# A change to a kernel

A Trainium2 kernel in raw Bass. Each change is traced through the code before it is run; then its result is given, and at the end why.

## The inputs

From the reference program:

~~~python
D_MODEL = 2048
BATCH = 1
SEQ = 256
DEPTH = 2
CHUNK = 64
Q_BLOCK = 128
HEAD_DIM = 128
EPS = 1e-6
A_HEADS = 6
A_DIM = A_HEADS * HEAD_DIM
B_HEADS = 6
B_Q_LORA = 512
B_KV_LORA = 256
B_NOPE = 128
B_ROPE = 64
B_V = 128
B_DIM = B_HEADS * B_V
ROPE_THETA = 10000.0
C_HEADS = 4
C_QK = 64
C_V = 2 * C_QK
C_DIM = C_HEADS * C_V
REL_BUCKETS = 32
REL_MAX_DIST = 128
D_MIX = A_DIM + B_DIM + C_DIM
IN_SIZES = (A_DIM, A_DIM, A_DIM, A_HEADS, A_DIM,
            B_Q_LORA, B_KV_LORA, B_ROPE, B_DIM,
            2 * C_HEADS * C_QK, 2 * C_HEADS * C_QK, C_DIM, C_DIM)
IN_OFFSETS = tuple(int(v) for v in np.cumsum(IN_SIZES)[:-1])
N_IN = int(sum(IN_SIZES))
DEPTH_2 = 1
RW_HEADS = 16
RW_HEAD_DIM = 64
RW_WIDTH = RW_HEADS * RW_HEAD_DIM
RW_DECAY_RANK = 64
RW_ICL_RANK = 64
RW_GATE_RANK = 160
RW_GN_EPS = 64e-5
RW_SPLITS = (RW_WIDTH, RW_WIDTH, RW_WIDTH, RW_DECAY_RANK, RW_ICL_RANK, RW_GATE_RANK)
RW_IN = 3 * RW_WIDTH + RW_DECAY_RANK + RW_ICL_RANK + RW_GATE_RANK
def setup_inputs(seed=0):
    out = dict(first_inputs(seed))
    for name, value in second_inputs(seed + 1).items():
        if name != "x":
            out[name + "_2"] = value
    return out
def setup_inputs(seed=0):
    import zlib
    import numpy as np
    out = dict(_drawn_inputs(seed))
    spreads = {}
    factors = {'mla_q_norm_g': 6.771,
     'mla_kv_norm_g': 5.353,
     'diff_subln_g': 3.464,
     'w_decay_up_2': 4.476,
     'k_k_2': 18.993,
     'ln_x_w_2': 26.055,
     'ln_x_b_2': 27.071,
     'kv_norm_g_2': 6.901,
     'norm_ffn_g_2': 13.223,
     'norm_final_g_2': 8.069}
    for name, (base, spread) in spreads.items():
        noise = np.random.default_rng([zlib.crc32(name.encode()), seed]).standard_normal(out[name].shape)
        drawn = base * np.exp(spread * noise) if base else spread * noise
        out[name] = __import__('jax').numpy.asarray(drawn.astype(out[name].dtype))
    for name, factor in factors.items():
        out[name] = (out[name] * factor).astype(out[name].dtype)
    return out
~~~

## The kernel

This version passes the check below. Parts that the changes do not touch are left out, as marked.

~~~python
import math
from contextlib import ExitStack
import numpy as np
import concourse.bass as bass
from concourse import mybir
F32 = mybir.dt.float32
U32 = mybir.dt.uint32
F32R = mybir.dt.float32r
ALU = mybir.AluOpType
ACT = mybir.ActivationFunctionType
AX = mybir.AxisListType
P = 128
D_MODEL = 2048
SEQ = 256
DEPTH = 2
TB = SEQ // P
DT = D_MODEL // P
# ... lines 18 to 22 left out
MISC = 0
# ... lines 24 to 27 left out
N_FEATURE_MAJOR = 43
N_PROJ = 53
# ... lines 30 to 35 left out
RING = 4
GROUP = 8
QUARTER = 4
SLOT = DT * P
BIAS_J = 383
BIAS_PITCH = 384
SA_HEADS = 16
BIAS_HEADS = C_HEADS + SA_HEADS
KEYS = 3 * P
# ... lines 45 to 57 left out
def split(K, act, dve, src, hi, lo, chunks, ready=None):
    def rounds():
        for i, c in enumerate(chunks):
            if ready:
                ready(act, i)
            K.nc.scalar.activation(hi[:, c, :], src[:, c, :], ACT.Copy).then_inc(K.s_hi_x, 1)
    def rests():
# ... lines 65 to 70 left out
def rms_norm(K, gain, out, halves=True, squares=None):
    nc, xT, rs = K.nc, K.xT, K.rs
    sq = K.mix if squares is None else squares
    with nc.Block() as block:
        @block.scalar
        def _(act):
# ... lines 77 to 80 left out
            if halves:
                split(K, act, None, out, K.xh, K.xl, QUADS, lambda e, i: e.wait_ge(K.s_h, 4 * i + 4))[0]()
# ... lines 83 to 102 left out
def ring_groups(eng, lo, hi, body):
    first = min(hi, -(-max(lo, 1) // GROUP) * GROUP)
    for tile in range(lo, first):
        body(tile % GROUP, tile // GROUP)
    full = (hi - first) // GROUP
    if full >= 2:
        with eng.Fori(first // GROUP, first // GROUP + full) as group:
            for slot in range(GROUP):
                body(slot, group)
    else:
        full = 0
    for tile in range(first + full * GROUP, hi):
        body(tile % GROUP, tile // GROUP)
def raw_ready(eng, K, g):
    eng.wait_ge(K.arrived[g % RING], 16 * (g // RING + 1))
def stream_weights(K, sp, source, lo, hi):
    def load(slot, group):
        if not (isinstance(group, int) and group * GROUP + slot < RING):
            sp.wait_ge(K.raw_used, group * GROUP + slot - RING + 1)
        sp.dma_start(K.ring[:, slot % RING, :], source(group * GROUP + slot)).then_inc(K.arrived[slot % RING], 16)
    ring_groups(sp, lo, hi, load)
def round_weights(K, act, slot, group, raws):
    act.wait_ge(K.arrived[slot % RING], (group * (GROUP // RING) + slot // RING + 1) * 16)
    for q in range(4):
        n = (group * GROUP + slot - raws) * 4 + q
        if not (isinstance(n, int) and n < 4):
            act.wait_ge(K.quarters_used, n - 3)
        cols = slice(q * QUARTER * P, (q + 1) * QUARTER * P)
        K.nc.scalar.activation(K.wh[:, q, :], K.ring[:, slot % RING, cols], ACT.Copy).then_inc(K.rounded, 1)
def rest_weights(K, dve, slot, group, raws):
    for q in range(4):
        n = (group * GROUP + slot - raws) * 4 + q
        dve.wait_ge(K.rounded, n + 1)
        cols = slice(q * QUARTER * P, (q + 1) * QUARTER * P)
        K.nc.vector.tensor_tensor(K.wl[:, q, :], K.ring[:, slot % RING, cols], K.wh[:, q, :].bitcast(F32), ALU.subtract)\
# ... lines 138 to 144 stand in the diff
        for b in range(QUARTER):
# ... lines 146 to 172 stand in the diff
        dst = out[:, bass.ds(group * GROUP + slot, 1), :].rearrange("p o t -> p (o t)")
        if parity == 0:
            K.nc.scalar.activation(dst, K.ps[slot][:, 0:SEQ], ACT.Copy).then_inc(K.evacuated[0], 1)
        else:
            K.nc.vector.tensor_copy(dst, K.ps[slot][:, 0:SEQ]).then_inc(K.evacuated[1], 1)
    def tile(slot, group):
        (rest_weights if parity else round_weights)(K, eng, slot, group, 0)
        if slot:
# ... lines 181 to 187 stand in the diff
        self.K, self.eng, self.name = K, eng, name
    def __call__(self, instruction):
        self.K.steps[self.name] = self.K.steps.get(self.name, 0) + 1
        instruction.then_inc(self.K.sems[self.name], 1)
        self.eng.wait_ge(self.K.sems[self.name], self.K.steps[self.name])
def latent_projections(K):
    nc, feat, hT, mix, rs, ps, ring = K.nc, K.feat, K.up, K.mix, K.rs, K.ps, K.ring
# ... lines 195 to 206 left out
    with nc.Block() as block:
# ... lines 208 to 211 left out
        def _(act):
# ... lines 213 to 224 left out
            nc.scalar.activation(K.fw[fr, 0, :], K.fw[fr, 0, :], ACT.Ln, bias=K.one[fr, 0:1]).then_inc(K.s_fln, 1)
            act.wait_ge(K.s_lamsum, 1)
            nc.scalar.activation(K.lam[:, 0:2], ps[5][:, 256:258], ACT.Exp).then_inc(K.s_lamexp, 1)
            for n in range(0, N_OUT, 2):
                act.wait_ge(K.s_up, n + 1)
                nc.scalar.activation(out_tile(n), ps[n % 4][:, 0:SEQ], ACT.Copy).then_inc(K.s_up_out[0], 1)
# ... lines 231 to 233 left out
        def _(dve):
            link = Chain(K, dve, 'dve_self')
            nc.vector.tensor_scalar(fg, fg, lv[fr, V_FORGET:V_FORGET + 1], None, ALU.add).then_inc(K.s_fbias, 1)
# ... lines 237 to 259 left out
            for i in range(4):
                dve.wait_ge(K.s_rot, i + 1)
                turned, x = (ps[4][:, 0:SEQ], hT[:, 6 + i, :]) if i < 3 else (ps[5][:, 0:SEQ], ps[6][:, 0:SEQ])
                dst = hT[:, 6 + i, :] if i < 3 else feat[:, MISC, :]
                link(nc.vector.tensor_tensor(K.rope, turned, sin, ALU.mult))
                link(nc.vector.tensor_tensor(K.rope2, x, cos, ALU.mult))
                nc.vector.tensor_tensor(dst, K.rope2, K.rope, ALU.add).then_inc(K.s_rope, 1)
# ... lines 267 to 316 left out
def attention(K, jobs, prologue=None):
    nc, ps = K.nc, K.ps
    maps = [(j, m) for j, job in enumerate(jobs) for m in job["maps"]]
    first_map = [next(i for i, (k, _) in enumerate(maps) if k == j) for j in range(len(jobs))]
    of_job = lambda j: range(first_map[j], first_map[j] + len(jobs[j]["maps"]))
    M, J = len(maps), len(jobs)
# ... lines 323 to 325 left out
    with nc.Block() as block:
        @block.sync
        def _(sp):
            for job in [jobs[j] for j in range(J) if jobs[j]["bias"] is not None]:
# ... lines 330 to 332 left out
                for qb, cols, nk in parts:
                    src = bass.AP(K.toeplitz.tensor, job["bias"] * P * BIAS_PITCH + (SEQ - 1 - P * qb),
                                  [[BIAS_PITCH - 1, P], [1, nk]])
                    sp.dma_start(K.biasb[:, n % 2, cols], src).then_inc(K.s_biasld[n % 2], 16)
# ... lines 337 to 341 left out
                nc.gpsimd.tensor_tensor(K.biasb[:, n % 2, :], K.biasb[:, n % 2, :], job["mask"], ALU.add)\
                    .then_inc(K.s_bias, 1)
        @block.tensor
        def _(pe):
            def scores(m):
# ... lines 347 to 349 left out
                for qb, cols, nk in parts:
                    pr = mp["products"](qb * P, nk)
# ... lines 352 to 354 left out
            def turn(j):
                pe.wait_ge(K.s_probs, j + 1)
                if j >= 2:
                    pe.wait_ge(K.s_turned_out, j - 1)
                p = K.prob[:, of_job(j)[0] % NB, :]
                for i in range(3):
                    last = nc.tensor.transpose(ps[4 + j % 2][:, i * P:(i + 1) * P], p[:, i * P:(i + 1) * P], K.ident)
                last.then_inc(K.s_turned, 1)
            def values(j):
# ... lines 364 to 366 left out
                if j >= 2:
                    pe.wait_ge(K.s_heads, j - 1)
                pt = K.probT[:, j % 2, :]
# ... lines 370 to 380 stand in the diff
                if j >= 1:
                    values(j - 1)
        @block.scalar
        def _(act):
            def exps(m):
                scale = maps[m][1]["scale"]
# ... lines 387 to 407 left out
        def _(dve):
# ... lines 409 to 411 left out
            def add_and_max(m):
# ... lines 413 to 418 left out
                add = mp["additive"]
# ... lines 420 to 447 left out
            def head(j):
                job = jobs[j]
                dve.wait_ge(K.s_values, j + 1)
                src = ps[6 + j % 2][job["rows"], 0:SEQ]
                if job["gate"] is None:
                    nc.vector.tensor_copy(job["out"], src).then_inc(K.s_heads, 1)
                else:
                    nc.vector.tensor_tensor(job["out"], src, job["gate"], ALU.mult).then_inc(K.s_heads, 1)
# ... lines 456 to 466 left out
    feat, hT = K.feat, K.up
# ... lines 468 to 475 left out
        jobs.append(dict(maps=[dict(products=products, scale=SCALE_A, additive=K.causal, bias=None)], bias=None,
                         v=lambda kb, h=h: feat[:, AV + h, kb * P:(kb + 1) * P],
                         out=K.mix[:, h, :], gate=feat[:, GATE + h, :], rows=slice(0, P)))
# ... lines 479 to 483 left out
        jobs.append(dict(maps=[dict(products=products, scale=SCALE_B, additive=K.chunk, bias=None)], bias=None,
                         v=lambda kb, h=h: K.vB[:, h, kb * P:(kb + 1) * P],
                         out=K.mix[:, A_HEADS + h, :], gate=feat[:, GATE + A_HEADS + h, :], rows=slice(0, P)))
# ... lines 487 to 493 left out
        jobs.append(dict(maps=maps, bias=h, bias_no=h, mask=K.chunk,
                         v=lambda kb, h=h: feat[:, CV + h, kb * P:(kb + 1) * P],
                         out=K.mix[:, A_HEADS + B_HEADS + h, :], gate=None, rows=slice(0, P)))
    return jobs
def differential_norm(K):
    nc, mix, feat = K.nc, K.mix, K.feat
# ... lines 500 to 561 left out
RR, RK_, RV = 0, 8, 16
# ... lines 563 to 566 left out
BONUS, RG, KKT = 35, 43, 51
# ... lines 568 to 579 left out
CHUNK = 64
N_CHUNKS = SEQ // CHUNK
PAIRS = 8
DECAY = math.exp(-0.5)
TAKEN = -3e38
C_N, C_L, C_NT, C_AK = (C_ROT + P * i for i in range(4))
C_R = C_AK + P
# ... lines 587 to 592 left out
PEER_HEADS, PEER_KEYS, PEER_TOPK = 8, 128, 16
# ... lines 594 to 596 left out
    nc, feat, mix, rs, ps, ring, vec = K.nc, K.feat, K.mix, K.rs, K.ps, K.ring, K.vec
    acc, work = K.scor[:, 0, :], K.scor[:, 1, :]
# ... lines 599 to 687 left out
    feat, mix = K.feat, K.mix
# ... lines 689 to 693 left out
        jobs.append(dict(maps=[dict(products=products, scale=SCALE_C, additive=K.biasb[:, h % 2, :], bias=h)],
                         bias=C_HEADS + h, bias_no=h, mask=K.selmask,
                         v=lambda kb, h=h: feat[:, RG + h // 2, kb * P + 64 * (h % 2):kb * P + 64 * (h % 2) + 64],
                         out=feat[half, SQ + h // 2, :], gate=None, rows=half))
    return jobs
def time_mix_prepare(K):
    nc, feat, mix, ps, ring, vec = K.nc, K.feat, K.mix, K.ps, K.ring, K.vec
    T = feat[:, BONUS:BONUS + 8, :]
    R, KX, V = (feat[:, i:i + 8, :] for i in (RR, RK_, RV))
    KKX, A, LW = feat[:, KKT:KKT + 8, :], mix[:, 8:16, :], mix[:, 0:8, :]
# ... lines 704 to 706 left out
    def head_sums(pe, src, bank, done):
# ... lines 708 to 710 left out
        last.then_inc(done, 1)
    K.head_sums = head_sums
    with nc.Block() as block:
# ... lines 714 to 772 left out
        def _(act):
# ... lines 774 to 794 left out
            nc.scalar.activation(LW, LW, ACT.Exp, scale=-1.0).then_inc(K.s_exps, 1)
        @block.tensor
        def _(pe):
# ... lines 798 to 825 left out
            pe.wait_ge(K.s_rk, 1)
            pe.wait_ge(K.s_lora_a, 16)
            pe.wait_ge(K.s_lora_g, 8)
# ... lines 829 to 896 stand in the diff
                at = bass.ds(chunk * CHUNK, CHUNK)
                for dst, src in ((keys, feat[:, KKT:KKT + 8, at]), (adds, mix[:, 8:16, at])):
# ... lines 899 to 949 stand in the diff
    quads = lambda x: x.rearrange("p (n two) t -> p n (two t)", two=2)
    with nc.Block() as block:
        @block.tensor
        def _(pe):
            K.head_sums(pe, Y, 0, K.s_means)
# ... lines 955 to 957 left out
        def _(act):
            act.wait_ge(K.s_centred, 1)
            nc.scalar.activation(T1, Y, ACT.Square).then_inc(K.s_sq2, 1)
            act.wait_ge(K.s_means, 2)
            for n in range(4):
                last = nc.scalar.activation(quads(T2)[:, n, :], ps[4 + n][:, :], ACT.Sqrt, bias=K.gneps[:, 0:1],
                                            scale=1.0 / 64)
# ... lines 965 to 983 left out
def branches(K):
    nc, feat, mix, ps = K.nc, K.feat, K.mix, K.ps
# ... lines 986 to 988 left out
    with nc.Block() as block:
# ... lines 990 to 993 left out
        def _(pe):
            for j in range(DT):
                for o in range(3):
# ... lines 997 to 1003 left out
                    else:
                        for r in range(2):
                            tile_products(K, pe, *pos(j, o), RAWS, ps[bank + r][:, 0:SEQ], K.yh, K.yl,
                                          quarters=range(2 * r, 2 * r + 2))
        @block.scalar
        def _(act):
            for src, at in sources:
                nc.scalar.activation(K.yh[:, at, :], src, ACT.Copy).then_inc(K.s_hi_x, 1)
# ... lines 1012 to 1021 left out
        def _(dve):
            link = Chain(K, dve, 'dve_self')
            def merge(j):
# ... lines 1025 to 1030 left out
                nc.vector.tensor_tensor(mix[:, j, :], K.merge[:, 0, :], K.merge[:, 1, :], ALU.add).then_inc(K.s_merged, 1)
# ... lines 1032 to 1044 left out
def expert_queries(K):
    nc, feat, mix, ps, ring = K.nc, K.feat, K.mix, K.ps, K.ring
    S, X, H = feat[:, 16:32, :], feat[:, 32:48, :], mix
    RAWS = 4
    pos = lambda n: ((QUERY + n) % GROUP, (QUERY + n) // GROUP)
    tok = lambda t: t.rearrange("p a b -> p (a b)").rearrange("p (tb d) -> p tb d", tb=TB)
    with nc.Block() as block:
# ... lines 1052 to 1086 left out
        def _(act):
            def copy(n):
                tile_done(K, act, *pos(n), RAWS)
                nc.scalar.activation(feat[:, n, :], ps[n % 4][:, 0:SEQ], ACT.Copy).then_inc(K.s_queries, 1)
# ... lines 1091 to 1110 left out
    nc, feat = K.nc, K.feat
    S = feat[:, 16:32, :].rearrange("p a b -> p (a b)").rearrange("p (g n) -> p g n", n=P)
    cand = feat[:, 0:16, :].rearrange("p a b -> p (a b)").rearrange("p (g n) -> p g n", n=256)
    G = TB * PEER_HEADS
# ... lines 1115 to 1174 left out
def expert_rows(K, table, use, rows):
    nc, ring = K.nc, K.rowbuf
    GROUPS = SLOTS // ROWS
# ... lines 1178 to 1221 left out
def experts(K, peer_u, peer_v):
    nc, feat, mix, ring = K.nc, K.feat, K.mix, K.rowbuf
    tok = lambda t: t.rearrange("p a b -> p (a b)").rearrange("p (tb d) -> p tb d", tb=TB)
    X, H = tok(feat[:, 32:48, :]), tok(mix)
# ... lines 1226 to 1228 left out
    def add(dve, slot, col, tb):
# ... lines 1230 to 1242 left out
def final_norm(K, d_gain, out):
    nc, feat, mix, ring = K.nc, K.feat, K.mix, K.ring
    X = feat[:, 32:48, :].rearrange("p a b -> p (a b)").rearrange("p (tb d) -> p tb d", tb=TB)
    with nc.Block() as block:
        @block.sync
        def _(sp):
            sp.dma_start(ring[:, 0, :], d_gain.partition_broadcast(P)).then_inc(K.s_gain, 16)
            for tb in range(TB):
                sp.wait_ge(K.s_normed, tb + 1)
                sp.dma_start(out[tb * P:(tb + 1) * P, :], X[:, tb, :]).then_inc(K.s_stores, 16)
            sp.wait_ge(K.s_stores, 16 * TB)
# ... lines 1254 to 1269 left out
class Kernel:
    pass
# ... lines 1272 to 1308 left out
def clear(K, sems):
    for name in [n for n in K.steps if any(K.sems[n] is s for s in sems)]:
        del K.steps[name]
    with K.nc.Block() as block:
        @block.gpsimd
        def _(pool):
            for s in sems:
                pool.sem_clear(s)
def build(nc, d_const, d_x, rel_bias_t, onehot, d_vec, w_first, w_second, d_const2, d_vec2, d_gain1, peer_u, peer_v, d_gain2,
          out):
    K = Kernel()
    K.nc = nc
    with ExitStack() as ctx:
        def sb(name, shape, dt=F32):
            return ctx.enter_context(nc.sbuf_tensor(name, shape, dt))
        names = K.sems = {}
        K.steps = {}
        def sem(name):
            names[name] = ctx.enter_context(nc.semaphore(name))
            return names[name]
        K.d_const, K.d_x = d_const, d_x
        K.toeplitz = nc.dram_tensor("toeplitz", [BIAS_HEADS, P, BIAS_PITCH], F32, kind="Internal").ap()
        K.xT = sb("xT", [P, DT, SEQ])
        at = nc.sbuf_base
        K.arena = sb("arena", [P, 2 * RING * SLOT])
        K.ring = K.arena[:, 0:RING * SLOT].rearrange("p (s n) -> p s n", s=RING)
        K.rowbuf = K.arena[:, :].rearrange("p (s n) -> p s n", s=ROWS)
        K.up = K.arena[:, RING * SLOT:].rearrange("p (c t) -> p c t", t=SEQ)
        K.xh = nc.alloc_sbuf_tensor_at("xh", [P, DT, SEQ], F32R, offset=at + 4 * RING * SLOT)
        K.xl = nc.alloc_sbuf_tensor_at("xl", [P, DT, SEQ], F32R, offset=at + 4 * (RING * SLOT + DT * SEQ))
        at = nc.sbuf_base
        K.feat = sb("feat", [P, N_FEAT, SEQ])
# ... lines 1341 to 1353 stand in the diff
        K.onesrow = sb("onesrow", [P, SEQ])
        K.vec = sb("vec", [P, N_VEC2])
        K.eps = sb("eps", [P, 1])
        K.gneps = sb("gneps", [P, 1])
        K.selmask = sb("selmask", [P, KEYS])[:, :]
        K.iwt = sb("iwt", [P, 16])[:, :]
        K.top8 = sb("top8", [P, 16])[:, :]
        K.chunkdecay = sb("chunkdecay", [P, 32])[:, :]
        K.nowdecay = sb("nowdecay", [P, 8])
        K.numbers = sb("numbers", [P, 2 * ROWS], U32)
        K.identr = sb("identr", [P, P], F32R)
        K.fsum = sb("fsum", [P, 4])
        K.gsum = sb("gsum", [P, 16])[:, :]
        K.one = sb("one", [P, 1])
        K.lam = sb("lam", [P, 8])
        K.rmax = sb("rmax", [P, 64])
        K.nmax = sb("nmax", [P, 64])
        K.lsum = sb("lsum", [P, 64])
        free = K.xT[:, :, :].rearrange("p a b -> p (a b)")
        K.topv, K.topif = free[:, 0:512], free[:, 512:1024]
        K.topi = free[:, 1024:1536].bitcast(U32)
        K.best, K.gate, K.act = free[:, 1536:1792], free[:, 1792:2048], free[:, 2048:2304]
        K.besti, K.eid = free[:, 2304:2560].bitcast(U32), free[:, 2560:2816].bitcast(U32)
        K.half = free[:, 2816:3328].rearrange("p (c n) -> p c n", c=2)
        K.ab = free[:, 3328:3840].bitcast(U32).rearrange("p (c n) -> p c n", c=2)
# ... lines 1379 to 1384 stand in the diff
        K.relb = K.scor[0:32, 0, 0:BIAS_HEADS]
        K.oneh = K.prob[0:32, 0:2, :]
        K.ident = K.const[:, C_IDENT:C_IDENT + P]
        K.ones = K.const[:, C_ONES:C_ONES + P]
        K.ones64 = K.const[:, C_ONES64:C_ONES64 + P]
        K.rot = K.const[:, C_ROT:C_ROT + P]
        K.dup = K.const[:, C_DUP:C_DUP + P]
        K.duprot = K.const[:, C_DUPROT:C_DUPROT + P]
        K.causal = K.const[:, C_CAUSAL:C_CAUSAL + KEYS]
        K.chunk = K.const[:, C_CHUNK:C_CHUNK + KEYS]
        K.ps = [ctx.enter_context(nc.psum_tensor(f"ps{i}", [P, 512], F32)) for i in range(8)]
        K.s_const = sem("s_const")
        K.s_x = sem("s_x")
        K.s_line = sem("s_line")
        K.s_linep = sem("s_linep")
        K.s_vec = sem("s_vec")
        K.s_squares = sem("s_squares")
        K.s_sums = sem("s_sums")
        K.s_root = sem("s_root")
        K.s_partial = sem("s_partial")
        K.s_h = sem("s_h")
        K.raw_used = sem("raw_used")
        K.rounded = sem("rounded")
        K.rests = sem("rests")
        K.quarters_used = sem("quarters_used")
        K.s_hi_x = sem("s_hi_x")
        K.s_lo_x = sem("s_lo_x")
        K.s_identr = sem("s_identr")
        K.s_lat_sq = sem("s_lat_sq")
        K.s_lat_sum = sem("s_lat_sum")
        K.s_lat_root = sem("s_lat_root")
        K.s_fbias = sem("s_fbias")
        K.act_self = sem("act_self")
        K.s_fln = sem("s_fln")
        K.s_lamsum = sem("s_lamsum")
        K.s_lamexp = sem("s_lamexp")
        K.s_up = sem("s_up")
        K.s_gates = sem("s_gates")
        K.dve_self = sem("dve_self")
        K.s_shifted = sem("s_shifted")
        K.s_kk = sem("s_kk")
        K.s_root2 = sem("s_root2")
        K.s_lora = sem("s_lora")
        K.s_lora_g = sem("s_lora_g")
        K.s_lora_a = sem("s_lora_a")
        K.s_rk = sem("s_rk")
        K.s_decays = sem("s_decays")
        K.s_bonus = sem("s_bonus")
        K.s_exps = sem("s_exps")
        K.s_squash = sem("s_squash")
        K.s_sq2 = sem("s_sq2")
        K.s_sums2 = sem("s_sums2")
        K.s_iw = sem("s_iw")
        K.s_index = sem("s_index")
# ... lines 1439 to 1445 stand in the diff
        K.s_gate2 = sem("s_gate2")
        K.s_queries = sem("s_queries")
        K.s_tokens = sem("s_tokens")
        K.s_toturn = sem("s_toturn")
        K.s_keyscores = sem("s_keyscores")
        K.s_keyprod = sem("s_keyprod")
        K.s_gin = sem("s_gin")
        K.s_gexp = sem("s_gexp")
        K.s_numbers = sem("s_numbers")
        K.s_used = sem("s_used")
        K.s_pool = sem("s_pool")
        K.s_gelu = sem("s_gelu")
        K.s_gain = sem("s_gain")
        K.s_normed = sem("s_normed")
        K.s_stores = sem("s_stores")
        K.s_fsq = sem("s_fsq")
        K.s_froot = sem("s_froot")
# ... lines 1463 to 1484 left out
        K.arrived = [sem(f"arrived{i}") for i in range(RING)]
        K.rows_u = [sem(f"rows_u{i}") for i in range(ROWS)]
        K.rows_v = [sem(f"rows_v{i}") for i in range(ROWS)]
        K.evacuated = [sem("evacuated0"), sem("evacuated1")]
        tables(K, rel_bias_t, onehot)
        with nc.Fori(0, DEPTH) as layer:
# ... lines 1491 to 1498 left out
            with nc.Block() as block:
                @block.sync
                def _(sp):
                    stream_weights(K, sp, K.source, RING, N_PROJ + RING)
# ... lines 1503 to 1515 stand in the diff
            add_to_residual(K, N_PROJ + N_UP, K.source, FIRST_TILES, K.mix, N_UP)
            clear(K, list(names.values()))
        second(K, w_second, d_const2, d_vec2, d_gain1, peer_u, peer_v, d_gain2, out, names)
# ... lines 1519 to 1568 left out
def tiles_of(w):
    k, n = w.shape
    return w.reshape(k // P, P, n // P, P).transpose(2, 1, 0, 3).reshape(n // P, P, k)
# ... lines 1572 to 1596 left out
def one_hot_buckets():
    hot = np.zeros((32, 2, BIAS_PITCH), np.float32)
    for t, steps in enumerate(((8, 12, 16, 23, 32, 46, 64, 91), (8, 15, 27, 50, 91, 166))):
        for j in range(BIAS_J):
            rel = j - (SEQ - 1)
            n = abs(rel)
            bucket = n if n < 8 else 7 + sum(n >= s for s in steps)
            hot[bucket + (16 if rel > 0 else 0), t, j] = 1.0
    return hot
def first_weights(w_in, w_uq, w_ukv, w_out):
    def layer(l):
# ... lines 1608 to 1614 stand in the diff
        ukv = np.concatenate([ukv[:, :, 0].reshape(256, -1), ukv[:, :, 1].reshape(256, -1)], axis=1)
        blocks = np.concatenate([
            tiles_of(uq).reshape(9, P, 4, P).transpose(0, 2, 1, 3).reshape(-1, P, P),
# ... lines 1618 to 1624 stand in the diff
    for l in range(DEPTH):
        v[l, :, V_NORM:V_NORM + DT] = columns(i["norm_g"][l])
        v[l, :, V_CQ:V_CQ + 4] = columns(i["mla_q_norm_g"][l])
        v[l, :, V_CKV:V_CKV + 2] = columns(i["mla_kv_norm_g"][l])
        v[l, :, V_SUBLN] = i["diff_subln_g"][l]
        for n, name in enumerate(("lambda_q1", "lambda_q2", "lambda_k1", "lambda_k2")):
# ... lines 1631 to 1646 left out
def second_weights(w_in, w_uk, w_uv, w_decay, w_icl, w_gate, w_a, w_b, w_out, w_query, sub_keys):
    rw, q, ckv, iq, ik, iw, gates = np.split(w_in, np.cumsum([3360, 1024, 256, 512, 64, 8]), axis=1)
    z = lambda n: np.zeros((D_MODEL, n), np.float32)
    proj = np.concatenate([rw, z(32), iw, z(64 - 8), q, ckv, iq, ik, ik], axis=1)
# ... lines 1651 to 1656 left out
    both = np.concatenate([tiles_of(w_a), tiles_of(w_b)], axis=2)
    branch = np.stack([ga, gb, both], axis=1).reshape(3 * DT, P, SLOT)
    keys = sub_keys.reshape(2 * PEER_HEADS, P, P).transpose(2, 0, 1).reshape(1, P, SLOT)
# ... lines 1660 to 1691 left out
~~~

## The check

Each version is built for the chip and then run in the instruction-level simulator with its race detector on. The run must end, and the outputs must be finite and agree with the reference within bounds. A version can fail by a data race, a semaphore race, a deadlock, NaN or inf, wrong values, a read of memory that it has not written, or a refusal by the build. The simulator fills memory that was never written with NaN and refuses most reads of bytes that still belong to an earlier tile. The race detector takes semaphore waits and drains, with what follows from them, as order. Queue order serves between TensorE's matmuls and transposes, except in the row-tile case below; on another engine it does not order a compute instruction's write after an earlier compute instruction's read, whatever the distance. It also counts as data races, when nothing orders them, two engines on one PSUM bank and 32-partition quadrant, reads included; two matmuls from different row tiles of one tiling mode into one bank and quadrant; and two Pool instructions in which different Q7 cores both read or both write the same 16 partitions, the cores being counted from each operand's start partition. A wait on an engine's compute instruction covers its earlier compute instructions. Most reads of SBUF or PSUM bytes last written under another tensor's name are refused, padding included.

## Change 1, to the kernel above

~~~diff
--- before.py
+++ after.py
@@ -138,7 +138,7 @@
             .then_inc(K.rests, 1)
     dve.wait_ge(K.rests, (group * GROUP + slot - raws) * 4 + 4)
     dve.sem_inc(K.raw_used, 1)
-def tile_products(K, pe, slot, group, raws, out, xh, xl, token_major=False, quarters=range(4), first=0):
+def tile_products(K, pe, slot, group, raws, out, xh, xl, quarters=range(4), first=0):
     nc = K.nc
     for q in quarters:
         pe.wait_ge(K.rests, (group * GROUP + slot - raws) * 4 + q + 1)
@@ -146,27 +146,52 @@
             c = q * QUARTER + b - first
             wh, wl = (w[:, q, b * P:(b + 1) * P] for w in (K.wh, K.wl))
             begin, end = q == quarters[0] and b == 0, q == quarters[-1] and b == QUARTER - 1
-            if token_major:
-                for tb in range(TB):
-                    t, o = slice(tb * P, (tb + 1) * P), out[:, tb * P:(tb + 1) * P]
-                    nc.tensor.matmul(o, xh[:, c, t], wh, start=begin and tb == 0, stop=False, skip_group_check=True)
-                    nc.tensor.matmul(o, xl[:, c, t], wh, start=False, stop=False, skip_group_check=True)
-                    last = nc.tensor.matmul(o, xh[:, c, t], wl, start=False, stop=end, skip_group_check=True)
-            else:
-                nc.tensor.matmul(out, wh, xh[:, c, :], start=begin, stop=False)
-                nc.tensor.matmul(out, wh, xl[:, c, :], start=False, stop=False)
-                last = nc.tensor.matmul(out, wl, xh[:, c, :], start=False, stop=end)
+            nc.tensor.matmul(out, wh, xh[:, c, :], start=begin, stop=False)
+            nc.tensor.matmul(out, wh, xl[:, c, :], start=False, stop=False)
+            last = nc.tensor.matmul(out, wl, xh[:, c, :], start=False, stop=end)
         last.then_inc(K.quarters_used, 1)
 def tile_done(K, eng, slot, group, raws):
     eng.wait_ge(K.quarters_used, (group * GROUP + slot - raws) * 4 + 4)
-def project(K, pe, lo, hi, token_major=False):
+def bank_free(K, pe, slot, group):
+    if not (isinstance(group, int) and group == 0):
+        pe.wait_ge(K.evacuated[slot % 2], (group - 1) * (GROUP // 2) + slot // 2 + 1)
+def project(K, pe, lo, hi):
     def tile(slot, group):
-        if not (isinstance(group, int) and group == 0):
-            pe.wait_ge(K.evacuated[slot % 2], (group - 1) * (GROUP // 2) + slot // 2 + 1)
-        tile_products(K, pe, slot, group, 0, K.ps[slot][:, 0:SEQ], K.xh, K.xl, token_major)
+        bank_free(K, pe, slot, group)
+        tile_products(K, pe, slot, group, 0, K.ps[slot][:, 0:SEQ], K.xh, K.xl)
     ring_groups(pe, lo, hi, tile)
-def split_and_copy(K, eng, parity, hi, out):
+def project_values(K, pe, lo, hi):
+    nc = K.nc
+    for g in range(lo, hi, 2):
+        for t in range(2):
+            bank_free(K, pe, (g + t) % GROUP, (g + t) // GROUP)
+        for t in range(2):
+            for q in range(4):
+                pe.wait_ge(K.rests, (g + t) * 4 + q + 1)
+                for b in range(2):
+                    c = 8 * t + 2 * q + b
+                    wh, wl = (w[:, q, b * SEQ:(b + 1) * SEQ] for w in (K.wh, K.wl))
+                    for tb in range(TB):
+                        x, out = slice(tb * P, (tb + 1) * P), K.ps[(g + tb) % GROUP][:, 0:SEQ]
+                        nc.tensor.matmul(out, K.xh[:, c, x], wh, start=(c == 0), stop=False)
+                        nc.tensor.matmul(out, K.xl[:, c, x], wh, start=False, stop=False)
+                        last = nc.tensor.matmul(out, K.xh[:, c, x], wl, start=False, stop=(c == DT - 1))
+                last.then_inc(K.quarters_used, 1)
+def split_and_copy(K, eng, parity, hi, out, values=None):
+    def copy_values(g):
+        if (g - values) % 2:
+            g -= 1
+            eng.wait_ge(K.quarters_used, 4 * (g + 2))
+            tb = 1 - parity
+            src = K.ps[(g + tb) % GROUP][:, 0:SEQ].rearrange("p (h v) -> p h v", h=2)
+            dst = out[:, g:g + 2, tb * P:(tb + 1) * P]
+            if parity == 0:
+                K.nc.scalar.activation(dst, src, ACT.Copy).then_inc(K.evacuated[0], 1)
+            else:
+                K.nc.vector.tensor_copy(dst, src).then_inc(K.evacuated[1], 1)
     def copy(slot, group):
+        if values and isinstance(group, int) and group * GROUP + slot >= values:
+            return copy_values(group * GROUP + slot)
         if slot % 2 != parity:
             return
         tile_done(K, eng, slot, group, 0)
@@ -181,7 +206,10 @@
             copy(slot - 1, group)
         elif not (isinstance(group, int) and group == 0):
             copy(GROUP - 1, group - 1)
-    ring_groups(eng, 0, hi, tile)
+    whole = (values or hi) // GROUP * GROUP
+    ring_groups(eng, 0, whole, tile)
+    for g in range(whole, hi):
+        tile(g % GROUP, g // GROUP)
     copy((hi - 1) % GROUP, (hi - 1) // GROUP)
 class Chain:
     def __init__(self, K, eng, name):
@@ -370,11 +398,11 @@
                 nc.tensor.matmul(ps[6 + j % 2][r, 0:SEQ], job["v"](0), pt[:, 0:2 * P], start=True, stop=False)
                 nc.tensor.matmul(ps[6 + j % 2][r, P:SEQ], job["v"](1), pt[:, 2 * P:3 * P], start=False, stop=True)\
                     .then_inc(K.s_values, 1)
-            for m in of_job(0):
+            for m in [*of_job(0), *of_job(1)]:
                 scores(m)
             for j in range(J + 1):
-                if j + 1 < J:
-                    for m in of_job(j + 1):
+                if j + 2 < J:
+                    for m in of_job(j + 2):
                         scores(m)
                 if j < J:
                     turn(j)
@@ -829,68 +857,96 @@
             head_sums(pe, T, 0, K.s_bonus)
 def time_mix_chunks(K):
     nc, feat, mix, ps = K.nc, K.feat, K.mix, K.ps
-    scratch = K.arena[:, :]
-    place = [0]
+    arenas = [K.arena[:, :], K.spare[:, :], mix[:, 0:8, :].rearrange("p a b -> p (a b)")]
+    left = [2 * RING * SLOT, 8 * QUARTER * P, 8 * SEQ]
     def take(n):
-        place[0] += n
-        return scratch[:, place[0] - n:place[0]]
+        a = next(a for a in range(3) if left[a] >= n)
+        left[a] -= n
+        return arenas[a][:, left[a]:left[a] + n]
     wide = lambda: take(PAIRS * P).rearrange("p (a b) -> p a b", b=P)
     four = lambda: take(4 * P).rearrange("p (a b) -> p a b", b=P)
     keys, adds, puts, vals, state = (wide() for _ in range(5))
-    N, L, NT, AKT, tokB, tokK, tokV = (four() for _ in range(7))
-    N2, N2T, N4, N4T, N8, Q, XT, X, X2, Z, U, W, SA = (four() for _ in range(13))
-    RBT, RKT = (take(4 * 64).rearrange("p (a b) -> p a b", b=64) for _ in range(2))
     recv = take(PAIRS * 64).rearrange("p (a b) -> p a b", b=64)
-    assert place[0] <= 2 * RING * SLOT
+    halves = []
+    for _ in range(2):
+        b = Kernel()
+        b.tokB, b.tokK, b.tokV, b.N, b.L, b.NT, b.AKT, b.N2, b.N2T, b.N4, b.N4T, b.N8, b.Q, b.X, b.Z = (
+            four() for _ in range(15))
+        b.X2, b.U, b.W, b.SA, b.XT = b.N, b.NT, b.N2T, b.N4T, b.N8
+        b.RBT, b.RKT = (take(4 * 64).rearrange("p (a b) -> p a b", b=64) for _ in range(2))
+        halves.append(b)
     mask = lambda c, w=P: K.const[:, c:c + w].unsqueeze(1).to_broadcast([P, 4, w])
     eye = mask(C_IDENT)
     with nc.Block() as block:
         @block.gpsimd
         def _(pool):
-            nc.gpsimd.memset(scratch[:, 0:5 * PAIRS * P], 0.0)
+            for x in (keys, adds, puts, vals, state):
+                nc.gpsimd.memset(x, 0.0)
     def steps(hf):
-        g = lambda x, i: x[:, 4 * hf + i, :]
+        b = halves[hf]
+        at = slice(4 * hf, 4 * hf + 4)
         mul = lambda dst, m: (lambda src: nc.vector.tensor_tensor(dst, src, m, ALU.mult))
-        cp = lambda dst: (lambda src: nc.vector.tensor_copy(dst, src))
         plus = lambda dst, add: (lambda src: nc.vector.tensor_tensor(dst, src, add, ALU.add))
-        one = lambda a, b: (lambda i: [(a(i), b and b(i))])
-        f = lambda x: (lambda i: x[:, i, :])
-        G = lambda x: (lambda i: g(x, i))
+        cp = lambda dst, scale=1.0: (lambda src: nc.scalar.activation(dst, src, ACT.Copy, scale=scale))
+        f = lambda x, y: (lambda i: [(x[:, i, :], y[:, i, :])])
+        k, a, p, v, s, r = (x[:, at, :] for x in (keys, adds, puts, vals, state, recv))
+        turn = lambda x: (lambda i: [(x[:, i, :], None)])
+        later = feat[:, RR + 4 * hf:RR + 4 * hf + 4, bass.ds(K.chunk_no * CHUNK, CHUNK)]
+        decay = K.nowdecay[:, at].unsqueeze(2).to_broadcast([P, 4, P])
         return [
-            ("N", one(G(keys), G(adds)), P, [mul(N, mask(C_N)), mul(L, mask(C_L))], []),
-            ("NT", one(G(adds), G(keys)), P, [mul(NT, mask(C_NT))], []),
-            ("N2", one(f(NT), f(N)), P, [cp(N2)], ["N", "NT"]),
-            ("AKT", one(G(puts), G(keys)), P, [mul(AKT, mask(C_AK))], []),
-            ("N2T", one(f(N), f(NT)), P, [cp(N2T), lambda src: nc.vector.tensor_tensor(Q, NT, eye, ALU.add)], ["N", "NT"]),
-            ("RBT", one(G(adds), G(recv)), 64, [mul(RBT, mask(C_R, 64))], []),
-            ("N4", one(f(N2T), f(N2)), P, [cp(N4)], ["N2T"]),
-            ("RKT", one(G(puts), G(recv)), 64, [mul(RKT, mask(C_R, 64))], []),
-            ("N4T", one(f(N2), f(N2T)), P, [cp(N4T)], ["N2T"]),
-            ("Q2", one(f(N2), f(Q)), P, [plus(Q, Q)], ["N2T"]),
-            ("N8", one(f(N4T), f(N4)), P, [cp(N8)], ["N4T"]),
-            ("tokV", one(G(vals), None), P, [cp(tokV)], []),
-            ("Q3", one(f(N4), f(Q)), P, [plus(Q, Q)], ["Q2", "N4"]),
-            ("tokB", one(G(adds), None), P, [cp(tokB)], []),
-            ("Q4", one(f(N8), f(Q)), P, [plus(Q, Q)], ["Q3", "N8"]),
-            ("tokK", one(G(puts), None), P, [cp(tokK)], []),
-            ("XT", one(f(L), f(Q)), P, [cp(XT), lambda src: nc.vector.tensor_tensor(Z, src, eye, ALU.add)], ["Q4"]),
-            ("X", one(f(Q), f(L)), P, [cp(X)], ["Q4"]),
-            ("U", lambda i: [(g(keys, i), g(state, i)), (AKT[:, i, :], tokV[:, i, :])], P, [cp(U)], ["tokV", "AKT"]),
-            ("X2", one(f(XT), f(X)), P, [cp(X2)], ["X", "XT"]),
-            ("W", one(f(Q), f(U)), P, [cp(W)], ["U"]),
-            ("Z", one(f(X2), f(Z)), P, [plus(Z, Z)], ["X2"]),
-            ("SA", one(f(Z), f(W)), P, [lambda src: nc.vector.tensor_scalar(SA, src, -1.0, None, ALU.mult)], ["Z", "W"]),
-            ("Y", lambda i: [(g(state, i), g(recv, i)), (SA[:, i, :], RBT[:, i, :]), (tokV[:, i, :], RKT[:, i, :])], 64,
-             [lambda src: nc.vector.tensor_copy(
-                 feat[:, RR + 4 * hf:RR + 4 * hf + 4, bass.ds(K.chunk_no * CHUNK, CHUNK)], src)], ["SA", "tokV"]),
-            ("S", lambda i: [(tokB[:, i, :], SA[:, i, :]), (tokK[:, i, :], tokV[:, i, :])], P,
-             [lambda src: nc.vector.tensor_tensor(state[:, 4 * hf:4 * hf + 4, :], src, state[:, 4 * hf:4 * hf + 4, :], ALU.add),
-              lambda src: nc.vector.tensor_tensor(
-                  state[:, 4 * hf:4 * hf + 4, :], state[:, 4 * hf:4 * hf + 4, :],
-                  K.nowdecay[:, 4 * hf:4 * hf + 4].unsqueeze(2).to_broadcast([P, 4, P]), ALU.mult)], ["SA", "Y"]),
+            ("NT", f(a, k), P, "D", [mul(b.NT, mask(C_NT)), lambda src: nc.vector.tensor_tensor(b.Q, b.NT, eye, ALU.add)], []),
+            ("N", f(k, a), P, "D", [mul(b.N, mask(C_N)), mul(b.L, mask(C_L))], []),
+            ("tokV", turn(v), P, "A", [cp(b.tokV)], []),
+            ("AKT", f(p, k), P, "D", [mul(b.AKT, mask(C_AK))], []),
+            ("N2", f(b.NT, b.N), P, "A", [cp(b.N2)], ["N", "NT"]),
+            ("N2T", f(b.N, b.NT), P, "A", [cp(b.N2T)], ["N", "NT"]),
+            ("RBT", f(a, r), 64, "D", [mul(b.RBT, mask(C_R, 64))], []),
+            ("RKT", f(p, r), 64, "D", [mul(b.RKT, mask(C_R, 64))], []),
+            ("Q2", f(b.N2, b.Q), P, "D", [plus(b.Q, b.Q)], ["N2"]),
+            ("N4", f(b.N2T, b.N2), P, "A", [cp(b.N4)], ["N2T"]),
+            ("N4T", f(b.N2, b.N2T), P, "A", [cp(b.N4T)], ["N2T"]),
+            ("tokB", turn(a), P, "A", [cp(b.tokB)], []),
+            ("Q3", f(b.N4, b.Q), P, "D", [plus(b.Q, b.Q)], ["Q2", "N4"]),
+            ("N8", f(b.N4T, b.N4), P, "A", [cp(b.N8)], ["N4T"]),
+            ("tokK", turn(p), P, "A", [cp(b.tokK)], []),
+            ("U", lambda i: [(k[:, i, :], s[:, i, :]), (b.AKT[:, i, :], b.tokV[:, i, :])], P, "A", [cp(b.U)], ["tokV", "AKT"]),
+            ("Q4", f(b.N8, b.Q), P, "D", [plus(b.Q, b.Q)], ["Q3", "N8"]),
+            ("X", f(b.Q, b.L), P, "A", [cp(b.X)], ["Q4"]),
+            ("XT", f(b.L, b.Q), P, "D", [lambda src: nc.vector.tensor_copy(b.XT, src), plus(b.Z, eye)], ["Q4"]),
+            ("W", f(b.Q, b.U), P, "A", [cp(b.W)], ["U"]),
+            ("X2", f(b.XT, b.X), P, "A", [cp(b.X2)], ["X", "XT"]),
+            ("Z", f(b.X2, b.Z), P, "D", [plus(b.Z, b.Z)], ["X2"]),
+            ("SA", f(b.Z, b.W), P, "A", [cp(b.SA, -1.0)], ["Z", "W"]),
+            ("S", lambda i: [(b.tokB[:, i, :], b.SA[:, i, :]), (b.tokK[:, i, :], b.tokV[:, i, :])], P, "D",
+             [plus(K.newstate[:, hf], s), lambda src: nc.vector.tensor_tensor(K.newstate[:, hf], K.newstate[:, hf], decay, ALU.mult)],
+             ["SA", "tokB", "tokK"]),
+            ("Y", lambda i: [(s[:, i, :], r[:, i, :]), (b.SA[:, i, :], b.RBT[:, i, :]), (b.tokV[:, i, :], b.RKT[:, i, :])], 64,
+             "A", [cp(later)], ["SA", "RBT", "RKT"]),
         ]
     with nc.Fori(0, N_CHUNKS) as chunk:
         K.chunk_no = chunk
+        order = [(hf, st) for both in zip(steps(0), steps(1)) for hf, st in enumerate(both)]
+        stores = {"D": 0, "A": 0}
+        stored = []
+        for _, st in order:
+            stores[st[3]] += 1
+            stored.append((st[3], stores[st[3]]))
+        number = {(hf, st[0]): n for n, (hf, st) in enumerate(order)}
+        done = {"D": K.stored_d, "A": K.stored_a}
+        def store(eng, mine):
+            for n, (hf, (name, prods, w, who, acts, needs)) in enumerate(order):
+                if who != mine:
+                    continue
+                eng.wait_ge(K.s_product, n + 1)
+                src = ps[n % 8][:, 0:4 * w].rearrange("p (a b) -> p a b", b=w)
+                for i, do in enumerate(acts):
+                    last = do(src)
+                    if i < len(acts) - 1:
+                        last.then_inc(K.between, 1)
+                        K.betweens += 1
+                        eng.wait_ge(K.between, K.betweens)
+                last.then_inc(done[mine], 1)
+                eng.wait_ge(done[mine], stored[n][1])
         with nc.Block() as block:
             @block.scalar
             def _(act):
@@ -899,51 +955,43 @@
                     for h in (slice(0, 64), slice(64, 128)):
                         last = nc.scalar.activation(dst[h, :, h], src[h], ACT.Copy)
                 last.then_inc(K.s_laid, 1)
+                store(act, "A")
             @block.vector
             def _(dve):
                 link = Chain(K, dve, 'dve_self')
                 at = bass.ds(chunk * CHUNK, CHUNK)
                 for dst, src in ((puts, feat[:, RK_:RK_ + 8, at]), (vals, feat[:, RV:RV + 8, at])):
                     for h in (slice(0, 64), slice(64, 128)):
-                        last = nc.vector.tensor_copy(dst[h, :, h], src[h])
+                        nc.vector.tensor_copy(dst[h, :, h], src[h])
                 nc.vector.tensor_copy(recv, feat[:, RR:RR + 8, at])
                 link(nc.vector.tensor_copy(K.nowdecay[:, :].rearrange("p (a o) -> p a o", o=1),
                                            K.chunkdecay.rearrange("p (a c) -> p a c", c=N_CHUNKS)[:, :, bass.ds(chunk, 1)]))
                 dve.sem_inc(K.s_laid, 1)
-                n = 0
+                K.betweens = 0
+                store(dve, "D")
+                dve.wait_ge(K.s_product, len(order))
                 for hf in range(2):
-                    for k, (name, prods, w, evac, needs) in enumerate(steps(hf)):
-                        dve.wait_ge(K.s_product, n + 1)
-                        src = ps[n % 8][:, 0:4 * w].rearrange("p (a b) -> p a b", b=w)
-                        for i, e in enumerate(evac):
-                            ins = e(src)
-                            if i < len(evac) - 1:
-                                link(ins)
-                        n += 1
-                        ins.then_inc(K.s_stored, 1)
-                        dve.wait_ge(K.s_stored, n)
+                    nc.vector.tensor_copy(state[:, 4 * hf:4 * hf + 4, :], K.newstate[:, hf])
             @block.tensor
             def _(pe):
                 pe.wait_ge(K.s_laid, 2)
-                n = 0
-                for hf in range(2):
-                    st = steps(hf)
-                    index = {s[0]: k for k, s in enumerate(st)}
-                    for k, (name, prods, w, evac, needs) in enumerate(st):
-                        need = max([index[x] + 1 + hf * len(st) for x in needs] + [n - 7])
-                        if need > 0:
-                            pe.wait_ge(K.s_stored, need)
-                        for i in range(4):
-                            out = ps[n % 8][:, i * w:(i + 1) * w]
-                            if name.startswith("tok"):
-                                last = nc.tensor.transpose(out, prods(i)[0][0], K.ident)
-                                continue
-                            pr = prods(i)
-                            for m, (a, b) in enumerate(pr):
-                                last = nc.tensor.matmul(out, a, b, start=(m == 0), stop=(m == len(pr) - 1))
-                        last.then_inc(K.s_product, 1)
-                        n += 1
-        clear(K, [K.s_laid, K.s_product, K.s_stored, K.dve_self])
+                for n, (hf, (name, prods, w, who, acts, needs)) in enumerate(order):
+                    for e in "DA":
+                        need = [stored[number[hf, x]][1] for x in needs if stored[number[hf, x]][0] == e]
+                        if n >= 8 and stored[n - 8][0] == e:
+                            need.append(stored[n - 8][1])
+                        if need:
+                            pe.wait_ge(done[e], max(need))
+                    for i in range(4):
+                        out = ps[n % 8][:, i * w:(i + 1) * w]
+                        pr = prods(i)
+                        if pr[0][1] is None:
+                            last = nc.tensor.transpose(out, pr[0][0], K.ident)
+                            continue
+                        for m, (x, y) in enumerate(pr):
+                            last = nc.tensor.matmul(out, x, y, start=(m == 0), stop=(m == len(pr) - 1))
+                    last.then_inc(K.s_product, 1)
+        clear(K, [K.s_laid, K.s_product, K.stored_d, K.stored_a, K.between, K.dve_self])
 def time_mix_finish(K):
     nc, feat, mix, ps, vec = K.nc, K.feat, K.mix, K.ps, K.vec
     Y, T1, T2 = feat[:, RR:RR + 8, :], mix[:, 8:16, :], mix[:, 0:8, :]
@@ -1341,13 +1389,16 @@
         K.yh = nc.alloc_sbuf_tensor_at("yh", [P, DT, SEQ], F32R, offset=at)
         K.yl = nc.alloc_sbuf_tensor_at("yl", [P, DT, SEQ], F32R, offset=at + 4 * BONUS * SEQ)
         K.mix = sb("mix", [P, DT, SEQ])
+        at = nc.sbuf_base
+        K.spare = nc.alloc_sbuf_tensor_at("spare", [P, 8 * QUARTER * P], F32, offset=at)
         K.wh = sb("wh", [P, 4, QUARTER * P], F32R)
         K.wl = sb("wl", [P, 4, QUARTER * P], F32R)
         K.vB = K.feat[:, N_PROJ:N_FEAT, :]
         K.const = sb("const", [P, N_CONST])
         K.biasb = sb("biasb", [P, 2, KEYS])
-        K.scor = sb("scor", [P, 3, KEYS])
-        K.prob = sb("prob", [P, 4, KEYS])
+        K.work = sb("work", [P, 7 * KEYS])
+        K.scor = K.work[:, 0:3 * KEYS].rearrange("p (n k) -> p n k", n=3)
+        K.prob = K.work[:, 3 * KEYS:].rearrange("p (n k) -> p n k", n=4)
         K.probT = sb("probT", [P, 2, KEYS])
         K.rs = sb("rs", [P, 2, SEQ])
         K.fw = sb("fw", [P, 2, SEQ])
@@ -1379,6 +1430,7 @@
         K.abf = K.feat[:, 48:50, :]
         K.start = K.const[:, C_START:C_START + SEQ]
         K.sig, K.merge = K.prob[:, :, 0:SEQ], K.scor[:, 0:2, 0:SEQ]
+        K.newstate = K.work[:, 0:8 * P].rearrange("p (h a b) -> p h a b", h=2, a=4)
         K.mean = K.prob[:, 0:2, 0:SEQ]
         K.rope, K.rope2 = K.scor[:, 0, 0:SEQ], K.scor[:, 1, 0:SEQ]
         K.lines = K.mix[:, 0:6, :].rearrange("p a b -> p (a b)").rearrange("p (l j) -> p l j", j=BIAS_PITCH)
@@ -1439,7 +1491,9 @@
         K.s_indexed = sem("s_indexed")
         K.s_laid = sem("s_laid")
         K.s_product = sem("s_product")
-        K.s_stored = sem("s_stored")
+        K.stored_d = sem("stored_d")
+        K.stored_a = sem("stored_a")
+        K.between = sem("between")
         K.s_means = sem("s_means")
         K.s_centred = sem("s_centred")
         K.s_merged = sem("s_merged")
@@ -1503,13 +1557,13 @@
                 @block.tensor
                 def _(pe):
                     project(K, pe, 0, N_FEATURE_MAJOR)
-                    project(K, pe, N_FEATURE_MAJOR, N_PROJ, token_major=True)
+                    project_values(K, pe, N_FEATURE_MAJOR, N_PROJ)
                 @block.scalar
                 def _(act):
-                    split_and_copy(K, act, 0, N_PROJ, K.feat)
+                    split_and_copy(K, act, 0, N_PROJ, K.feat, N_FEATURE_MAJOR)
                 @block.vector
                 def _(dve):
-                    split_and_copy(K, dve, 1, N_PROJ, K.feat)
+                    split_and_copy(K, dve, 1, N_PROJ, K.feat, N_FEATURE_MAJOR)
             latent_projections(K)
             attention(K, first_jobs(K))
             differential_norm(K)
@@ -1608,7 +1662,8 @@
         a_q, a_k, a_v, a_f, a_g, cq, ckv, krope, b_g, c_q, c_k, c_v, c_g = np.split(
             w_in[l], np.cumsum([768, 768, 768, 6, 768, 512, 256, 64, 768, 512, 512, 512]), axis=1)
         pad = np.zeros((D_MODEL, P - 64 - 6), np.float32)
-        proj = np.concatenate([krope, a_f, pad, cq, ckv, a_q, a_k, a_g, b_g, c_g, c_q, c_k, a_v, c_v], axis=1)
+        proj = np.concatenate([krope, a_f, pad, cq, ckv, a_q, a_k, a_g, b_g, c_g, c_q, c_k], axis=1)
+        vals = np.concatenate([a_v, c_v], axis=1).reshape(2, 8, P, 5, SEQ).transpose(3, 0, 2, 1, 4).reshape(10, P, SLOT)
         uq = w_uq[l].reshape(512, B_HEADS, 192)
         uq = np.concatenate([uq[:, :, :P].reshape(512, -1), uq[:, :, P:].reshape(512, -1)], axis=1)
         ukv = w_ukv[l].reshape(256, B_HEADS, 2, P)
@@ -1618,7 +1673,7 @@
             tiles_of(ukv).reshape(12, P, 2, P).transpose(0, 2, 1, 3).reshape(-1, P, P),
             np.zeros((4, P, P), np.float32)])
         up = blocks.reshape(N_UP, DT, P, P).transpose(0, 2, 1, 3).reshape(N_UP, P, SLOT)
-        return np.concatenate([tiles_of(proj), up, tiles_of(w_out[l])])
+        return np.concatenate([tiles_of(proj), vals, up, tiles_of(w_out[l])])
     return np.stack([layer(l) for l in range(DEPTH)])
 def first_vectors(i):
     v = np.zeros((DEPTH, P, N_VEC), np.float32)
~~~

### Trace

1. The diff, hunk by hunk.
   - `tile_products`/`project` lose `token_major`; `bank_free` is factored out.
   - `project_values` handles tiles 43..52 in pairs, using two PSUM banks per pair. `split_and_copy` gains `values` and a static tail.
   - Attention issues scores two jobs ahead instead of one.
   - `time_mix_chunks` takes scratch from arena, `spare` and `mix[:, 0:8]`. Its halves interleave, ACT and DVE both evacuate, and the semaphores are `stored_d`, `stored_a` and `between`.
   - `spare` lies at the base before `wh`; `scor` and `prob` become views of `work`; `newstate` is a view of `work`.
   - The call sites and the weight packing for `vals` change.

2. Does the packing match the matmul? `reshape(2, 8, P, 5, SEQ).transpose(3, 0, 2, 1, 4)` gives 5 pairs × 2 tiles × [P, 8 × 256]. Quarter q (512 columns) holds row chunks 2q and 2q+1. The code uses `c = 8 * t + 2 * q + b` and columns `b * SEQ`, which agrees. `proj` without values has 1+4+2+6+6+6+6+4+4+4 = 43 tiles, equal to `N_FEATURE_MAJOR`, and values add 10, giving 53. The output is 128 tokens × 256 values, i.e. 1 KiB in one bank. `start=(c == 0)` falls once per bank, at t=0, q=0, b=0; the two token blocks use different banks, so neither clears the other's bits.

3. Do the bank waits count correctly? For g=43 the banks are 3 and 4. Tile 43 waits `evacuated[1]` >= 4·4+1+1 = 18, the count after tile 35; tile 44 waits `evacuated[0]` >= 19, after tile 36. For g=49, banks 1 and 2 need 21 and 22, i.e. tiles 41 and 42. For g=51, banks 3 and 4 need 22 and 23, the copies of pair 43/44. ACT takes tb=1, bank g+1 (even), and increments `evacuated[0]`; DVE takes tb=0, bank g (odd). After tile 42 the counts are 22 and 21, so pair 43 makes them 23 and 22. These agree.

4. Can the copies stall the weight pipeline? `whole = 43 // 8 * 8 = 40`; tiles 8..39 are in the loop and 40..52 static. At tile 45, `copy(44)` becomes g=43 and waits 4·45 = 180 quarters. Rounding tile 45 has already needed up to 180 (n=183), so the PE owes nothing further. `copy(43)` does nothing. The final `copy(52)` gives g=51 and waits 212 = 53·4, which the PE reaches. Final counts 27 and 26 equal the number of even and odd tiles. With `values=None`, the loop to `whole` plus the tail covers each tile once.

5. Does `dst` have the layout that `v` reads? `out[:, g:g + 2, tb * P:(tb + 1) * P]` takes src viewed as `p (h v)`: head g+h, token block tb. This is what `feat[:, AV + h, kb * P:...]` expects. ACT and DVE write disjoint token halves.

6. Could two-ahead scores block? The wait at the head of `scores` is left out (lines 347-349), so the bank count is not visible. Transposes and values use banks 4..7, leaving 0..3 for scores. With four banks, a two-map job j+2 reuses the banks of job j, whose release is needed before `s_probs` reaches j+1, for which `turn(j)` waits anyway. For single-map jobs it is looser. In the second part `out=feat[half, SQ + h // 2, :]` is written by job h at its own half; scores of later jobs use other halves, and reading earlier only helps. Nothing printed makes a cycle.

7. Does the scratch fit? Capacities are 16384, 4096 and 2048 floats. Five wides and `recv` use 5632 of the arena, leaving 10752. Half 0 takes 15·512 + 512 = 8192, leaving 2560. Half 1 puts 5 fours there, 8 in `spare` (exactly 4096), and 2 plus RBT and RKT in `mix` (1536 of 2048). It fits. `spare` has 16 KiB per partition, the size of `wh` plus `wl`. Each `spare` buffer is written by an evacuation before the PE reads it, and `round_weights` rewrites `wh` under its own name afterwards. `mix[:, 0:8]` held LW; `time_mix_finish` uses that range as its own temporary T2, and `adds` comes from `mix[:, 8:16]`. The printed code shows no later reader of LW.

8. Are the aliases safe?
   - U overwrites NT: NT's readers are products N2, N2T and DVE's `Q`, all before product U by PE order and the `stored_d` wait.
   - X2 overwrites N: the same readers.
   - W overwrites N2T: readers N4 and N4T precede W.
   - SA overwrites N4T: reader N8.
   - XT overwrites N8: reader Q4, and the ACT write is ordered through Q4's wait on N8.
   
   ACT and DVE both wait for `s_product` n+1, and the Trainium skill's PSUM and tensor engine pages state that matmuls complete in program order, so one count covers all earlier reads.

9. Are any operands unwaited? Q2 lists only N2; `Q` is the last action of NT, and N2 already waited for NT on `stored_d`. N4 lists N2T, whose `stored_a` number is after N2's. W reads Q, waited for at X. Z reads `b.Z`, the last action of XT, waited for at X2. S lists SA, tokB and tokK; tokV was waited for at U. Y lists SA, RBT and RKT. Bank n%8 waits for store n-8 on whichever engine did it. All waits point backwards, so no cycle forms.

10. Is same-engine order closed? Two-action stores wait on `between`; every store waits on `done[mine]`. `K.betweens = 0` is set in the vector block after the scalar block is traced, but every "A" step has one action, so ACT never touches it. `between`, `stored_d` and `stored_a` are cleared in each loop trip.

11. State: S writes `newstate` = (src + s)·decay, and `state` is copied only after `s_product` 50, which includes product Y (n=48, 49). Last D store is S of half 1, which DVE has waited on. The result equals the old update. `newstate` takes floats 0..1023 of `work`, inside `scor`, under one tensor name, so later `scor` uses see no foreign name. Y's store overwrites `feat[RR]` of the chunk, which DVE copied to `recv` before `s_laid`, and the PE waited for 2.

12. Legality: `cp(b.SA, -1.0)` is a Copy with an immediate scale, which ACT computes as func(scale·in). PSUM reads are fp32 on ACT and DVE; Pool only memsets SBUF. Hidden callers passing `token_major` cannot be seen.

13. Weighing: no fault emerges from the printed lines. The riskiest new access is ACT's write of aliased buffers such as `b.U` over `b.NT`, closed by `eng.wait_ge(K.s_product, n + 1)`. The remaining doubt is the hidden `scores` wait and hidden users of `mix[:, 0:8]`. The forecast is a pass.

Verdict before the run: it passes the check (chance of passing: 81 in 100).

### Result

The version passed the check.

## Why change 1 passed

A near version failed with a data race:

~~~text
PsumBankConflict: PSUM bank conflict (core 0): DVE READ(ps3) and the earlier Activation READ(ps3) both use PSUM bank 3, partitions 0-31, and nothing orders them: the earlier instruction is Activation instruction #213 and engine DVE is only synchronized with Activation instructions through #212.
Prior Instruction I-2497 : ACT Activation wait:S[quarters_used]>=180 out=[dt.float32@feat_set+11008:[[15104, 128], [256, 2], [1, 128]]] in=[dt.float32@ps3_set:[[512, 128], [1, 256]], 0, 1, 0] func=ActivationFunctionType.Copy  update:S[evacuated0]++1
[cut]
~~~

From that version to this one:

~~~diff
--- before.py
+++ after.py
@@ -164,5 +164,4 @@
     nc = K.nc
     for g in range(lo, hi, 2):
-        out = K.ps[g % GROUP]
         for t in range(2):
             bank_free(K, pe, (g + t) % GROUP, (g + t) // GROUP)
@@ -174,10 +173,8 @@
                     wh, wl = (w[:, q, b * SEQ:(b + 1) * SEQ] for w in (K.wh, K.wl))
                     for tb in range(TB):
-                        x, o = slice(tb * P, (tb + 1) * P), out[:, tb * SEQ:(tb + 1) * SEQ]
-                        nc.tensor.matmul(o, K.xh[:, c, x], wh, start=(c == 0 and tb == 0), stop=False,
-                                         skip_group_check=True)
-                        nc.tensor.matmul(o, K.xl[:, c, x], wh, start=False, stop=False, skip_group_check=True)
-                        last = nc.tensor.matmul(o, K.xh[:, c, x], wl, start=False, stop=(c == DT - 1),
-                                                skip_group_check=True)
+                        x, out = slice(tb * P, (tb + 1) * P), K.ps[(g + tb) % GROUP][:, 0:SEQ]
+                        nc.tensor.matmul(out, K.xh[:, c, x], wh, start=(c == 0), stop=False)
+                        nc.tensor.matmul(out, K.xl[:, c, x], wh, start=False, stop=False)
+                        last = nc.tensor.matmul(out, K.xh[:, c, x], wl, start=False, stop=(c == DT - 1))
                 last.then_inc(K.quarters_used, 1)
 def split_and_copy(K, eng, parity, hi, out, values=None):
@@ -186,6 +183,7 @@
             g -= 1
             eng.wait_ge(K.quarters_used, 4 * (g + 2))
-            src = K.ps[g % GROUP][:, parity * SEQ:(parity + 1) * SEQ].rearrange("p (h v) -> p h v", h=2)
-            dst = out[:, g:g + 2, parity * P:(parity + 1) * P]
+            tb = 1 - parity
+            src = K.ps[(g + tb) % GROUP][:, 0:SEQ].rearrange("p (h v) -> p h v", h=2)
+            dst = out[:, g:g + 2, tb * P:(tb + 1) * P]
             if parity == 0:
                 K.nc.scalar.activation(dst, src, ACT.Copy).then_inc(K.evacuated[0], 1)
~~~

The place where it could most easily have broken is the pair of token-block results in `project_values`, which ACT and DVE both evacuate after the same wait, `eng.wait_ge(K.quarters_used, 4 * (g + 2))`. For g=43 that is 180, so nothing orders one engine's copy after the other's. What keeps them apart is `K.ps[(g + tb) % GROUP][:, 0:SEQ]` together with `tb = 1 - parity`: DVE reads bank 43 % 8 = 3 and ACT reads bank 4.

The near version put both blocks in `K.ps[g % GROUP]`, at columns `parity * SEQ:(parity + 1) * SEQ`. Its message shows this: DVE READ(ps3) against Activation READ(ps3), the latter waiting `S[quarters_used]>=180`. The columns were disjoint and both accesses were reads, yet the bank and quadrant were shared.

The deciding rule comes from the message and from the Trainium skill's page on PSUM, which agree: two engines on one bank and 32-partition quadrant at once collide, reads included. That page reports it on silicon as an error with mostly wrong read data.

The split also lets each bank's first matmul carry `start=(c == 0)`, and `bank_free` already waits for both banks of a pair.

On a chip. No chip run of this version is shown, and a pass in the simulator leaves that open.

The trace in hindsight. The forecast was right. Step 3 decided it: "ACT takes tb=1, bank g+1 (even)", DVE bank g (odd); its counts 18, 19, 21, 22 and 23 recount correctly. It never named the shared-bank read hazard as the risk; step 13 chose the U-over-NT alias instead.

Step 7's placement recounts correctly: the two 256-float takes of RBT and RKT come last and `mix` holds 2048, so the order is 5 in the arena, 8 in `spare`, 2 in `mix`, then RBT and RKT go to the first arena with room, but 2560 − 5·512 = 0, hence `mix`; the figure 1536 stands. Step 8 overstates at "the same readers": only products N2 and N2T read N, since DVE's `Q` reads NT; its conclusion is unaffected.

Steps 6 and 7 rested on left-out lines: the head of `scores` and other users of `mix[:, 0:8]`. The pass settles both for the simulator.

To carry over. When a change lets ACT and DVE evacuate results behind one shared matmul count and nothing orders one engine's copy after the other's, check that they read different PSUM banks (or quadrants); disjoint columns of one bank do not suffice then, even for two reads.
